# A change to a kernel

A Trainium2 kernel in raw Bass. Each change is traced through the code before it is run; then its result is given, and at the end why.

## The inputs

From the reference program:

~~~python
D_MODEL = 1024
BATCH = 1
SEQ = 1024
DEPTH = 1
D_MIX = D_MODEL
D_PLE = 256
DA = D_MIX // 2
HA = 4
DA_V = DA // HA
DA_QK = DA_V // 2
DB = D_MIX - DA
HB = 16
DB_H = DB // HB
D_IN = 3 * DA + 3 * DB
GRID_W = 64
WIN_R = 8
WIN_C = 16
Q_COLS = 16
K_COLS = 32
ROPE_THETA = 10000.0
EPS = 1e-6
Q_BLOCK = 128
NEG = -1e30
N_GROUPS = 4
EXPERTS_PER_GROUP = 8
N_EXPERTS = N_GROUPS * EXPERTS_PER_GROUP
TOP_K = 2
D_EXPERT = 512
MOE_BLOCK = 128
DEPTH_2 = 2
CHUNK = 64
D_MIX_2 = D_MODEL
D_RET = D_MIX_2 // 2
D_SB = D_MIX_2 - D_RET
RET_HEADS = 4
RET_HEAD_DIM = D_RET // RET_HEADS
SB_HEADS = 8
SB_HEAD_DIM = D_SB // SB_HEADS
ROPE_BASE = 10000.0
ADA_SCALE = 0.2
SPLIT_SIZES = [D_RET] * 4 + [D_SB] * 4
D_IN_2 = sum(SPLIT_SIZES)
_drawn_inputs = setup_inputs
def setup_inputs(seed=0):
    out = dict(first_inputs(seed))
    for name, value in second_inputs(seed + 1).items():
        if name != "x":
            out[name + "_2"] = value
    return out
def setup_inputs(seed=0):
    import zlib
    import numpy as np
    out = dict(_drawn_inputs(seed))
    spreads = {}
    factors = {'g_qa': 2.821,
     'g_ka': 2.707,
     'lam_q1': 2.734,
     'lam_k2': 6.045,
     'g_sub': 3.097,
     'g_qb': 8.0,
     'g_kb': 8.0,
     'rpb': 3.646,
     'g_ffn': 2.7,
     'g_plg': 8.0,
     'g_ple': 6.71,
     'norm_g_2': 8.0,
     'b_ada_2': 4.494,
     'final_g_2': 2.797}
    for name, (base, spread) in spreads.items():
        noise = np.random.default_rng([zlib.crc32(name.encode()), seed]).standard_normal(out[name].shape)
        drawn = base * np.exp(spread * noise) if base else spread * noise
        out[name] = __import__('jax').numpy.asarray(drawn.astype(out[name].dtype))
    for name, factor in factors.items():
        out[name] = (out[name] * factor).astype(out[name].dtype)
    return out
~~~

## The kernel

This version passes the check below. Parts that the changes do not touch are left out, as marked.

~~~python
import concourse.bass as bass
import numpy as np
from concourse import mybir
from contextlib import ExitStack
F = mybir.dt.float32
R = mybir.dt.float32r
BF = mybir.dt.bfloat16
I32 = mybir.dt.int32
ACT = mybir.ActivationFunctionType
ALU = mybir.AluOpType
X = mybir.AxisListType.X
P = 128
SEQ = 1024
DM = 1024
NT = SEQ // P
KT = DM // P
CH = 512
EPS = 1e-6
BIG = 1e30
class Scope:
    def __init__(self, nc, tag, stack):
        self.nc, self.tag, self.stack = nc, tag, stack
# ... lines 23 to 27 left out
    def sb(self, name, shape, dt=F):
        return self.stack.enter_context(self.nc.sbuf_tensor(f"{self.tag}_{name}", shape, dt))
    def sem(self, name):
        self.handles.append(self.nc.alloc_semaphore(name=f"{self.tag}_{name}"))
        return self.handles[-1]
    def pool_sem(self, name):
        return self.nc.alloc_semaphore(name=f"{self.tag}_{name}")
    def sems(self, name, n):
        return [self.sem(f"{name}{i}") for i in range(n)]
# ... lines 37 to 45 left out
def dense_phase(nc, k, tag, src, w, dst, kinds, gain=None, shift=None, rope=None, head=None,
                head_gain=None, resid=None, gate=None, times=None, order=None, after=None, turned=None, begun=False, begin=None, final=None, opening=None):
    C = len(kinds)
    order = order or list(range(C))
    kinds = [kinds[o] for o in order]
    head = head and [head[o] for o in order]
    head_gain = {c: head_gain[o] for c, o in enumerate(order) if head_gain and o in head_gain}
    norm = gain is not None
# ... lines 54 to 59 stand in the diff
        return NT * sum(flags[:c])
    def columns(c):
        return slice(order[c] * CH, (order[c] + 1) * CH)
    with ExitStack() as stack:
        s = Scope(nc, tag, stack)
        x = k.x
        xh = s.sb("xh", [P, KT, SEQ], R)
        xl = s.sb("xl", [P, KT, SEQ], R)
        raw = [k.early, s.sb("raw", [P, KT, CH])]
        wh, wl = k.w_split if begun or begin else [s.sb(n, [P, 2, KT, CH], R) for n in ("wh", "wl")]
        SPLITS, DONE = C + 1 if begin else C, KT if begun else 0
# ... lines 71 to 74 left out
        raw_loaded, stored, extra_loaded = (s.sems(n, 2) for n in ("raw_loaded", "stored", "extra_loaded"))
# ... lines 76 to 79 left out
        w_hi, w_lo, product, out_ready = (s.sem(n) for n in ("w_hi", "w_lo", "product", "out_ready"))
        t_hi, t_lo = s.sem("t_hi"), s.sem("t_lo")
        rows, consts = [], []
        if norm:
            junk = s.sb("junk", [P, DM], BF)
            ss, ms, sd, rs = (s.sb(n, [P, NT]) for n in ("ss", "ms", "sd", "rs"))
            gain_b, shift_b = k.rows
            if not begun:
                rows.append((gain_b[:], row_to_all(gain, DM)))
# ... lines 89 to 97 stand in the diff
                                   "hd_gained", "hd_cos", "hd_sin"))
            if any(has_rope):
                RD = rope[2]
                cos_t = s.sb("cos", [P, NT, RD // 2])
                sin_t = s.sb("sin", [P, NT, RD])
                consts.append((cos_t[:], rope[0].rearrange("(t p) d -> p t d", p=P)))
                consts.append((sin_t[:], rope[1].rearrange("(t p) d -> p t d", p=P)))
            hg = {}
            for c, row in head_gain.items():
                hg[c] = s.sb(f"hg{c}", [P, head[c]])
# ... lines 108 to 118 stand in the diff
                consts.append((gate_b[:], row_to_all(gate, DM)))
        if final is not None:
            FB = 3
            fx = [k.x[0], k.x[1], k.rows[1]]
            consts.append((k.rows[0][:], row_to_all(final[0], DM)))
            f_junk = s.sb("f_junk", [P, DM], BF)
            f_ss, f_ms, f_sd, f_rs = (s.sb(n, [P, NT]) for n in ("f_ss", "f_ms", "f_sd", "f_rs"))
            f_loaded, f_saved = s.pool_sems("f_loaded", FB), s.sems("f_saved", FB)
            f_squared, f_meaned, f_rooted, f_inverted, f_ready = (s.sem(n) for n in (
# ... lines 128 to 132 left out
        def _(sp):
# ... lines 134 to 142 left out
            def load_extra(c, t, p):
                rows = bass.ds(t * P, P)
                sp.dma_start(rt[p][:], resid[rows, columns(c)]).then_inc(extra_loaded[p], 16)
                if times is not None:
                    sp.dma_start(tt[p][:], times[rows, columns(c)]).then_inc(extra_loaded[p], 16)
            def tile(c, t, p, ahead):
                sp.wait_ge(out_ready, c * NT + t + 1)
                sp.dma_start(dst[bass.ds(t * P, P), columns(c)], out[p][:]).then_inc(stored[p], 16)
                if extras and ahead is not None:
                    load_extra(*ahead, p)
            def save(t):
                sp.wait_ge(f_ready, t + 1)
                sp.dma_start(final[1][t * P:(t + 1) * P, :], fx[t % FB][:]).then_inc(f_saved[t % FB], 16)
# ... lines 156 to 162 stand in the diff
                    sp.dma_start(raw[c % 2][:], w_v[:, :, columns(c + 2)]).then_inc(raw_loaded[c % 2], 16)
                elif c + 2 == C and after is not None:
                    sp.wait_ge(w_lo, KT * (C - 1) - DONE)
                    load_early(sp, k, *after)
                if final is not None and c + 1 == C:
# ... lines 168 to 175 left out
                    continue
                with sp.Fori(0, NT // 2 - 1) as j:
                    for p in range(2):
                        tile(c, 2 * j + p, p, (c, 2 * j + p + 2))
# ... lines 180 to 186 stand in the diff
                if not begun:
                    pool.dma_start(x[p][:, 0:NK * P], src[p * P:(p + 1) * P, 0:NK * P]).then_inc(x_loaded[p], 16)
            with pool.Fori(0, NT // 2 - 1) as j:
# ... lines 190 to 192 left out
            if final is not None:
# ... lines 194 to 210 left out
        def _(act):
# ... lines 212 to 222 left out
            def take(t, p):
                act.wait_ge(x_turned, t + 1)
                act.copy(xh[:, 0:NK, bass.ds(t * P, P)], psT[p][:, 0:NK * P].rearrange("p (k n) -> p k n", k=NK)).then_inc(x_hi, 1)
            def take_turned(half):
                if turned is not None:
                    cols = slice(half * CH, (half + 1) * CH)
                    act.copy(xh[:, NK:, cols], turned[:, :, cols]).then_inc(t_hi, 1)
# ... lines 230 to 238 stand in the diff
                    else:
                        act.activation(out[p][:], k.ps[:, 2 + p, :], ACT.Silu).then_inc(out_ready, 1)
                elif is_head[c]:
                    act.copy(y[p][:], k.ps[:, 2 + p, :]).then_inc(h_val, 1)
                    if has_norm[c]:
                        act.activation(y2[p][:], k.ps[:, 2 + p, :], ACT.Square).then_inc(hd_sq, 1)
                        n = before(has_norm, c) + t
                        act.wait_ge(hd_ms, n + 1)
                        G = CH // head[c]
                        act.activation(hsd[:, 0:G], hms[:, 0:G], ACT.Sqrt).then_inc(hd_sd, 1)
                elif kind == "gated":
                    if not isinstance(t, int) or c * NT + t > 0:
                        act.wait_ge(mid_done, c * NT + t)
                    act.activation(sg[:], k.ps[:, 2 + p, :], ACT.Sigmoid).then_inc(sg_done, 1)
# ... lines 253 to 260 left out
                        scale(0, 0, 0)
                    split(0, kt)
            scale(1, 1, 0)
# ... lines 264 to 271 stand in the diff
                        act.activation(f_junk[:], fx[t % FB][:], ACT.Square, accum_out=f_ss[:, t:t + 1]).then_inc(f_squared, 1)
                        act.wait_ge(f_meaned, t + 1)
                        act.activation(f_sd[:, t:t + 1], f_ms[:, t:t + 1], ACT.Sqrt).then_inc(f_rooted, 1)
                    continue
                if c + 1 < C:
# ... lines 277 to 301 left out
        def _(dve):
# ... lines 303 to 321 left out
            def take(t, p):
                dve.wait_ge(x_hi, t + 1)
                cols = bass.ds(t * P, P)
                dve.tensor_tensor(xl[:, 0:NK, cols], psT[p][:, 0:NK * P].rearrange("p (k n) -> p k n", k=NK),
                                  xh[:, 0:NK, cols].bitcast(F), ALU.subtract).then_inc(x_lo, 1)
            def take_turned(half):
                if turned is not None:
                    cols = slice(half * CH, (half + 1) * CH)
                    dve.wait_ge(t_hi, half + 1)
# ... lines 331 to 337 stand in the diff
                    dve.wait_ge(h_val, h + 1)
                    if has_norm[c]:
                        D = head[c]
# ... lines 341 to 343 left out
                        dve.tensor_reduce(hss[:, 0:G], y2[p][:].rearrange("p (g d) -> p g d", d=D), X,
                                          ALU.add).then_inc(hd_ss, 1)
# ... lines 346 to 361 left out
                    if has_rope[c]:
# ... lines 363 to 373 left out
                        dve.tensor_tensor(out[p][:], y2[p][:], z[p][:], ALU.add).then_inc(out_ready, 1)
                elif kinds[c] == "resid":
                    dve.wait_ge(extra_loaded[p], n_extra * (c * NT // 2 + j + 1))
                    dve.wait_ge(product, g + 1)
                    dve.wait_ge(stored[p], 16 * (c * NT // 2 + j))
# ... lines 379 to 395 stand in the diff
                dve.tensor_scalar(f_ms[:, one], f_ss[:, one], 1.0 / DM, EPS, ALU.mult, ALU.add).then_inc(f_meaned, 1)
                dve.wait_ge(f_rooted, t + 1)
                dve.reciprocal(f_rs[:, one], f_sd[:, one]).then_inc(f_inverted, 1)
                dve.wait_ge(f_inverted, t + 1)
                dve.scalar_tensor_tensor(out=fx[t % FB][:], in0=fx[t % FB][:], scalar=f_rs[:, one], in1=k.rows[0][:],
                                         op0=ALU.mult, op1=ALU.mult).then_inc(f_ready, 1)
            take_turned(0)
            if not begun:
                with dve.Fori(0, KT // 2) as kt:
# ... lines 405 to 449 left out
        def _(pe):
            def turn(t):
                p = t % 2
                if norm:
                    pe.wait_ge(x_ready, t + 1)
                else:
                    pe.wait_ge(x_loaded[p], 16 * (t // 2 + 1))
                if t >= 2:
                    pe.wait_ge(x_lo, t - 1)
                for kt in range(NK):
                    last = pe.transpose(psT[p][:, kt * P:(kt + 1) * P], x[p][:, kt * P:(kt + 1) * P], k.ident[:])
                last.then_inc(x_turned, 1)
            def multiply(c, b, t):
                p = t % 2
                for kt in range(KT):
                    if isinstance(c, int) and t == 0 and not begun:
                        pe.wait_ge(w_lo, kt + 1)
                    tok = slice(t * P, (t + 1) * P)
                    o = k.ps[:, 2 + p, :]
                    wb = [v[:, bass.ds(b, 1), kt, :].rearrange("p o n -> p (o n)") for v in (wh, wl)]
                    pe.matmul(o, xh[:, kt, tok], wb[0], start=(kt == 0), stop=False)
# ... lines 471 to 476 stand in the diff
            for t in range(NT):
                if t + 1 < NT:
                    turn(t + 1)
                pe.wait_ge(x_lo, t + 1)
                if t >= 2:
                    pe.wait_ge(out_ready, t - 1)
# ... lines 483 to 494 stand in the diff
THRESHOLDS = -(-SEQ // BR)
MAX_BLOCKS = SEQ * TOP_K // BR + N_EXPERTS + 1
LEAST_BLOCKS = N_EXPERTS
SPARE = -(-MAX_BLOCKS * BR // P)
LAYERS = 2
D_PLE = 256
def router_phase(nc, k, src, gain, w_rg, w_re, consts, logit_fold, token_ids, p_src, w_ple, g_ple, ple, ahead_of_experts):
# ... lines 502 to 505 left out
    with ExitStack() as stack:
# ... lines 507 to 511 left out
        HALF = P // 2
# ... lines 513 to 519 left out
        tok = s.sb("tok", [P, TOP_K, NT, 3], I32)
# ... lines 521 to 524 left out
        gmax, gsum, gate, kmax = (s.sb(n, [P, NT]) for n in ("gmax", "gsum", "gate", "kmax"))
# ... lines 526 to 529 left out
        top = [s.sb(f"top{i}", [P, NT]) for i in range(2)]
# ... lines 531 to 536 left out
        place, mine = (s.sb(n, [P, NT, N_EXPERTS]) for n in ("place", "mine"))
# ... lines 538 to 607 left out
        def _(act):
# ... lines 609 to 614 left out
            def take(t, p):
                act.wait_ge(x_turned, t + 1)
                if t >= 2:
                    act.wait_ge(halved, t - 1)
                act.copy(xt[p][:], psT[p]).then_inc(x_out, 1)
# ... lines 620 to 649 left out
        def _(pe):
            def turn(t):
                pe.wait_ge(x_ready, t + 1)
                if t >= 2:
                    pe.wait_ge(x_out, t - 1)
                for kt in range(KT):
                    last = pe.transpose(psT[t % 2][:, kt * P:(kt + 1) * P], x[t % XB][:, kt::KT], k.ident[:])
                last.then_inc(x_turned, 1)
# ... lines 658 to 673 left out
            def half_logits(t):
# ... lines 675 to 677 left out
                for kt in range(KT):
                    part = slice(kt % 2 * HALF, (kt % 2 + 1) * HALF)
# ... lines 680 to 823 left out
    half = j % 2
# ... lines 825 to 830 left out
def expert_phase(nc, k, w1, w3, w2, h, after):
    HK = KT // 2
    YK = D_EXPERT // P
# ... lines 834 to 840 left out
        wh, wy = k.w_up, k.w_down
# ... lines 842 to 854 left out
        idx_loaded, row_loaded, gathered, stored = (s.pool_sem(n) for n in ("idx_loaded", "row_loaded", "gathered", "stored"))
# ... lines 856 to 1058 left out
HA, DQK, DV = 4, 64, 128
LAM_INIT = 0.8 - 0.6
def diff_attention_phase(nc, k, proj, dst, lams, g_sub, rpb, c, w_ada, b_ada, norm_g, mod):
    TILES = HA * NT
    with ExitStack() as stack:
# ... lines 1064 to 1077 left out
        sq, ms, sd, rs = (s.sb(n, [P, TILES]) for n in ("sq", "ms", "sd", "rs"))
# ... lines 1079 to 1084 left out
        psO = k.ps[:, 6, 0:DV]
        consts_loaded, loaded = s.sem("consts_loaded"), s.sems("loaded", 3)
        turned, taken, lowered = s.sem("turned"), s.sem("taken"), s.sem("lowered")
# ... lines 1088 to 1090 left out
        did, dots_done, edots_done, ms_done, sd_done, final, stored = (s.sem(n) for n in (
            "did", "dots_done", "edots_done", "ms_done", "sd_done", "final", "stored"))
# ... lines 1093 to 1096 left out
        GP, SPAN = P // GROUPS, 3 * DM * LAYERS // HA
        QN = SPAN // GROUPS
# ... lines 1099 to 1101 left out
        psM = k.ps[:, 7, 0:QN]
# ... lines 1103 to 1120 left out
            def load(i, first):
                sp.dma_start((qk_raw[0], qk_raw[1], v[first[i] // DV % HA % 2])[i][:], proj[:, bass.ds(first[i], DV)].rearrange("(t p) d -> p t d", p=P)
                             ).then_inc(loaded[i], 16)
# ... lines 1124 to 1204 left out
            def turn(h, g):
                i, b = divmod(g, 2)
                pe.wait_ge(loaded[i], 16 * (h + 1))
                if g > 1 and h == 0:
                    pe.wait_ge(lowered, g - 1)
                for q in range(4):
                    last = pe.transpose(psT[b][:, q * P:(q + 1) * P], qk_raw[i][:, 4 * b + q, :], k.ident[:])
                last.then_inc(turned, 1)
# ... lines 1213 to 1373 left out
HB, DB_H, GRID, ROWS, WIN_R, WIN_C = 16, 32, 64, 16, 8, 16
# ... lines 1375 to 1392 left out
    half = WIN_C // 2
    last = GRID - WIN_C
# ... lines 1395 to 1401 left out
def neighbourhood_phase(nc, k, proj, consts, after):
    Q0, K0, V0 = 3 * 512, 4 * 512, 5 * 512
    QC = 4 * DB_H
    with ExitStack() as stack:
# ... lines 1406 to 1408 left out
        PR = PC // GRID
# ... lines 1410 to 1423 left out
        own = s.sb("own", [P, QC])
# ... lines 1425 to 1428 left out
        psO, psR = ([k.ps[:, 6 + a, i * GRID:(i + 1) * GRID] for a in range(2)] for i in range(2))
        psP = [k.ps[:, 2 + a, 0:PC] for a in range(2)]
        consts_loaded, loaded, v_loaded, bias_loaded = s.sem("consts_loaded"), s.sems("loaded", 2), s.sems("v_loaded", 2), s.sems("bias_loaded", 2)
        spared, lowered, low_cleared = s.sem("spared"), s.sem("lowered"), s.sem("low_cleared")
        cleared, turned, taken = (s.sem(n) for n in ("cleared", "turned", "taken"))
# ... lines 1434 to 1485 left out
            def turn(q, j):
                i, m = divmod(j, PIECES // 2)
                if m == 0:
                    pe.wait_ge(loaded[i], 16 * (q + 1))
                if PIECES * q + j > 1:
                    pe.wait_ge(lowered, PIECES * q + j - 1)
                for n in range(2):
                    last = pe.transpose(psP[j % 2][:, n * P:(n + 1) * P], raw[i][:, 2 * m + n, :], k.ident[:])
                last.then_inc(turned, 1)
# ... lines 1495 to 1526 left out
        def _(act):
            act.preload_act_table(ACT.Exp)
            def take_high(q, j):
# ... lines 1530 to 1536 left out
                for h in range(4):
                    part = slice(h * DB_H, (h + 1) * DB_H)
# ... lines 1539 to 1549 left out
            def take(g):
                act.wait_ge(e_turned, 2 * g + 1)
                if g > 0:
                    act.wait_ge(multiplied, g)
                act.copy(eT[0][:], psT[0]).then_inc(eT_ready, 1)
# ... lines 1555 to 1573 left out
        def _(dve):
# ... lines 1575 to 1582 left out
            def take(g):
                dve.wait_ge(e_turned, 2 * g + 2)
                dve.wait_ge(eT_ready, 2 * g + 1)
                dve.tensor_copy(eT[1][:], psT[1]).then_inc(eT_ready, 1)
# ... lines 1587 to 1603 left out
            def take_low(q, j):
# ... lines 1605 to 1610 left out
                for h in range(4):
                    part, rows = slice(h * DB_H, (h + 1) * DB_H), slice(m * PR, (m + 1) * PR)
# ... lines 1613 to 1645 left out
HR, DR = 4, 128
def retention_phase(nc, k, tag, proj, dst, decay, q_decay, k_decay, tile_decay):
    RET = HR * DR
    with ExitStack() as stack:
# ... lines 1650 to 1663 left out
        loaded = [s.sems(f"loaded{p}", 2) for p in range(2)]
        v_loaded, g_loaded, consts_loaded, stored = (s.sem(n) for n in ("v_loaded", "g_loaded", "consts_loaded", "stored"))
        turned, taken, kd_done, scored, kv_done, qd_done, sm_done, state_done, product = (s.sem(n) for n in (
            "turned", "taken", "kd_done", "scored", "kv_done", "qd_done", "sm_done", "state_done", "product"))
        stats_done, moments_done, ms_done, rooted, inverted, shifted, normed, y_done = (s.sem(n) for n in (
# ... lines 1669 to 1671 left out
        def part(ap):
            return ap.rearrange("(t p) d -> p t d", p=P)
# ... lines 1674 to 1676 left out
        def _(sp):
            def load(h):
                for i in range(2):
                    first = h * DR + i * RET
                    sp.dma_start(raw[h % 2][i][:], part(proj[:, first:first + DR])).then_inc(loaded[h % 2][i], 16)
# ... lines 1682 to 1697 left out
        def _(pe):
            def turn(h):
                for i in range(2):
                    pe.wait_ge(loaded[h % 2][i], 16 * (h // 2 + 1))
                    for b in range(2):
                        if 4 * h + 2 * i + b >= 2:
                            pe.wait_ge(taken, 4 * h + 2 * i + b - 1)
                        for n in range(4):
                            last = pe.transpose(psT[b][:, n * P:(n + 1) * P], raw[h % 2][i][:, 4 * b + n, :], k.ident[:])
                        last.then_inc(turned, 1)
            def score(h):
                p, ch = h % 2, slice(h * DR, (h + 1) * DR)
# ... lines 1710 to 1723 left out
            def output(h):
                p, ch = h % 2, slice(h * DR, (h + 1) * DR)
# ... lines 1726 to 1746 left out
        def _(act):
            def take(h):
                p = h % 2
                for i in range(4):
                    act.wait_ge(turned, 4 * h + i + 1)
                    if h >= 2 and i == 0:
                        act.wait_ge(scored, 2 * (h - 1))
                        act.wait_ge(qd_done, h - 1)
                    act.copy((qT, kT)[i // 2][p][:, (i % 2) * CH:(i % 2 + 1) * CH], psT[i % 2]).then_inc(taken, 1)
                if h >= 2:
                    act.wait_ge(kv_done, (NT - 1) * (h - 1))
                act.activation(kd[p][:], raw[p][1][:].rearrange("p t d -> p (t d)"), ACT.Copy, scale=k_dec[:, h:h + 1]).then_inc(kd_done, 1)
# ... lines 1759 to 1778 left out
        def _(dve):
            def decayed(h):
# ... lines 1781 to 1783 left out
                def tiles(ap):
# ... lines 1785 to 1820 left out
            def gated(u, h, a, b):
                p, ch = h % 2, slice(h * DR, (h + 1) * DR)
# ... lines 1823 to 1835 left out
                    decayed(2)
                    gated(1, *PARTS[1])
                    decayed(3)
# ... lines 1839 to 1870 stand in the diff
        def off(n):
            return max(P * UNITS[n][2] - CH * UNITS[n][1], 0)
        def cols(n):
            return slice(off(n), CH)
        def first(n):
            return UNITS[n][2] == 4 * UNITS[n][1] + 3
        def last(n):
            return UNITS[n][2] == 0
        def halves_before(n):
            return sum(last(m) for m in range(n))
        def carries_upto(n):
            return sum(not last(m) for m in range(n + 1))
# ... lines 1883 to 1902 stand in the diff
            else:
                engine.wait_ge(carried, carries_upto(n))
        @block.sync
        def _(sp):
            def load(pair):
                for i in (1, 0):
                    first_col = S0 + i * SB + pair * 2 * DS
                    sp.dma_start(raw[i][:], part(proj[:, first_col:first_col + 2 * DS])).then_inc(loaded[i], 16)
            load(0)
            for i, of in enumerate(consts):
                sp.dma_start(con[:, i, :], of).then_inc(con_loaded, 16)
# ... lines 1914 to 1930 stand in the diff
                i, b = (1 - group // 2), 1 - group % 2
                pe.wait_ge(loaded[i], 16 * (pair + 1))
                for t in range(4):
                    end = pe.transpose(bank[:, t * P:(t + 1) * P], raw[i][:, 4 * b + t, :], k.ident[:])
                end.then_inc(turned, 1)
            def score(n):
                pair, half, s = UNITS[n]
                p = pair % 2
                pe.wait_ge(lowered, 4 * (pair + 1))
# ... lines 1940 to 1943 left out
                for i, (kk, qq) in enumerate(((k_hi, q_hi), (k_lo, q_hi), (k_hi, q_lo))):
                    for a in range(2):
                        head = slice(a * DS, (a + 1) * DS)
                        end = pe.matmul(psZ[n % 2][:, a, cols(n)], kk[p][head, ks], qq[p][head, qs],
                                        start=(i == 0), stop=(i == 2 and not diagonal))
                if diagonal:
                    for a in range(2):
                        end = pe.matmul(psZ[n % 2][:, a, off(n):off(n) + P], ident_r[:], mask_r[:], start=False, stop=True)
                end.then_inc(scored, 1)
            def add_up(n):
# ... lines 1954 to 1960 left out
                for a in range(2):
                    end = pe.matmul(psT[:, a, cols(n)], upto_r[:], lo[n % 2][:, a, cols(n)], start=False, stop=True,
                                    skip_group_check=True)
                end.then_inc(summed, 1)
            def carry(n):
# ... lines 1966 to 1968 left out
                for i, part_ in enumerate((hi, lo)):
                    for a in range(2):
                        end = pe.matmul(psT[:, a, cols(n)], past_r[:], part_[n % 2][:, a, cols(n)], start=False, stop=(i == 1),
                                        skip_group_check=True)
                end.then_inc(carried, 1)
            def multiply(n):
                pair, half, s = UNITS[n]
                pe.wait_ge(w_done, n + 1)
                if n == 0:
                    pe.wait_ge(v_loaded, 16)
                if first(n) and n > 0:
                    pe.wait_ge(o_taken, halves_before(n))
                for a in range(2):
                    ch = (2 * pair + a) * DS
# ... lines 1983 to 1993 stand in the diff
            for n in range(3):
                score(n)
            for n in range(N):
                add_up(n)
                if n > 0:
# ... lines 1999 to 2014 stand in the diff
                to, b = (k_hi, q_hi)[group // 2][pair % 2], 1 - group % 2
                act.wait_ge(turned, 4 * pair + group + 1)
                if pair >= 2:
                    act.wait_ge(scored, PER * (pair - 1))
                act.activation(to[:, b * CH:(b + 1) * CH], bank, ACT.Copy,
                               scale=1.0 if group < 2 else DS ** -0.5).then_inc(taken, 1)
            def copy_z(n):
                if 0 <= n < N:
# ... lines 2023 to 2036 left out
            def high(n):
                if n < N:
# ... lines 2039 to 2041 left out
                    act.copy(hi[n % 2][:, 1, cols(n)], soft[n % 2][:, 1, cols(n)]).then_inc(hi1_done, 1)
            def weights(n):
# ... lines 2044 to 2054 stand in the diff
                if group == 1:
                    act.wait_ge(con_loaded, 48)
                    for i, to in enumerate((mask_r, upto_r, past_r)):
                        act.copy(to[:], con[:, i, :]).then_inc(con_done, 1)
                    act.copy(ident_r[:], k.ident[:]).then_inc(con_done, 1)
# ... lines 2060 to 2062 left out
            log(0)
            high(0)
            for n in range(N):
# ... lines 2066 to 2078 stand in the diff
                b = 1 - group % 2
                dve.wait_ge(taken, 4 * pair + group + 1)
                if pair >= 2:
                    dve.wait_ge(scored, PER * (pair - 1))
                to, of = ((k_lo, k_hi), (q_lo, q_hi))[group // 2]
                half = slice(b * CH, (b + 1) * CH)
                dve.scalar_tensor_tensor(out=to[pair % 2][:, half], in0=bank, scalar=1.0 if group < 2 else DS ** -0.5,
                                         in1=of[pair % 2][:, half].bitcast(F), op0=ALU.mult, op1=ALU.subtract).then_inc(lowered, 1)
# ... lines 2087 to 2092 left out
            def soften(n):
# ... lines 2094 to 2099 left out
                dve.tensor_copy(hi[n % 2][:, 0, cols(n)], soft[n % 2][:, 0, cols(n)]).then_inc(hi0_done, 1)
            def split(n):
                dve.wait_ge(hi0_done, n + 1)
                dve.wait_ge(hi1_done, n + 1)
                dve.tensor_tensor(lo[n % 2][:, :, cols(n)], soft[n % 2][:, :, cols(n)], hi[n % 2][:, :, cols(n)].bitcast(F),
                                  ALU.subtract).then_inc(lo_done, 1)
            def weigh(n):
                dve.wait_ge(summed, n + 1)
# ... lines 2108 to 2120 stand in the diff
            soften(0)
            cap(1)
            split(0)
            for n in range(N):
                weigh(n)
                if n + 1 < N:
                    soften(n + 1)
# ... lines 2128 to 2139 stand in the diff
    with ExitStack() as stack:
        k = Shared()
        k.ps = stack.enter_context(nc.psum_tensor("ps", [P, 8, CH], F))
        k.early, k.early_loads = stack.enter_context(nc.sbuf_tensor("early", [P, KT, CH], F)), 0
        k.early_loaded = stack.enter_context(nc.semaphore("early_loaded"))
        k.x = [stack.enter_context(nc.sbuf_tensor(f"x{p}", [P, DM], F)) for p in range(2)]
        k.rows = [stack.enter_context(nc.sbuf_tensor(f"rows{p}", [P, DM], F)) for p in range(2)]
        k.x_begun = [stack.enter_context(nc.semaphore(f"x_begun{p}")) for p in range(2)]
        k.rows_begun, k.begun_loads = stack.enter_context(nc.semaphore("rows_begun")), 0
        k.ident = stack.enter_context(nc.sbuf_tensor("ident", [P, P], F))
# ... lines 2150 to 2158 left out
        proj, att, h3, h4, h5 = (scratch(n, [SEQ, w]) for n, w in (
            ("proj", 6 * CH), ("att", DM), ("h3", DM), ("h4", DM), ("h5", DM)))
        h1 = scratch("h1", [SEQ + P, DM])
        ple, proj2, y, mod = scratch("ple", [SEQ, DM]), scratch("proj2", [SEQ, 8 * CH]), scratch("y", [SEQ, DM]), scratch("mod", [LAYERS, 3, DM])
# ... lines 2163 to 2167 left out
        diff_attention_phase(nc, k, proj, att, [a[n][0] for n in ("lam_q1", "lam_k1", "lam_q2", "lam_k2")],
                             a["g_sub"][0], a["rpb"][0], a["c_2"][0], a["w_ada_2"], a["b_ada_2"], a["norm_g_2"], mod)
# ... lines 2170 to 2173 left out
        def first_expert(sp):
            for j in range(4):
                load_up(sp, k, a["w1"][0], a["w3"][0], slice(0, 1), j)
            for j in range(2):
                load_down(sp, k, a["w2"][0], slice(0, 1), j)
        experts = ExitStack()
        k.w_up = [experts.enter_context(nc.sbuf_tensor(f"w_up{j}", [P, KT // 2, CH], F)) for j in range(4)]
        k.w_down = [experts.enter_context(nc.sbuf_tensor(f"w_down{j}", [P, D_EXPERT // P // 2, DM], F)) for j in range(2)]
        k.up_loaded = [stack.enter_context(nc.semaphore(f"up_loaded{j}")) for j in range(4)]
        k.down_loaded = [stack.enter_context(nc.semaphore(f"down_loaded{j}")) for j in range(2)]
        router_phase(nc, k, h1, a["g_ffn"][0], a["w_rg"][0], a["w_re"][0], a["router"], a["logit_fold"], a["token_ids"],
# ... lines 2185 to 2206 stand in the diff
def rope_table(dim):
    inv = (10000.0 ** (-np.arange(0, dim, 2, dtype=np.float32) / dim)).astype(np.float32)
    angle = (np.arange(SEQ, dtype=np.float32)[:, None] * inv[None, :]).astype(np.float32)
    return np.cos(angle), np.concatenate([-np.sin(angle), np.sin(angle)], axis=1)
def shape_constants():
    f = np.float32
    c = {"ident": np.eye(P, dtype=f), "triangle": np.triu(np.ones((P, P), f), 1)}
# ... lines 2214 to 2220 left out
    half, logit = np.arange(P)[:, None] % (P // 2), np.arange(N_GROUPS + N_EXPERTS)[None, :]
# ... lines 2222 to 2248 left out
~~~

## The check

Each version is built for the chip and then run in the instruction-level simulator with its race detector on. The run must end, and the outputs must be finite and agree with the reference within bounds. A version can fail by a data race, a semaphore race, a deadlock, NaN or inf, wrong values, a read of memory that it has not written, or a refusal by the build. The simulator fills memory that was never written with NaN and refuses most reads of bytes that still belong to an earlier tile.

## Change 1, to the kernel above

~~~diff
--- before.py
+++ after.py
@@ -54,6 +54,8 @@
     has_norm = [q in ("norm", "normrope") for q in kinds]
     has_rope = [q in ("normrope", "rope") for q in kinds]
     is_head = [a or b for a, b in zip(has_norm, has_rope)]
+    plain = ("copy", "silu", "silu_T")
+    stored_chunks = C - (kinds[-1] == "silu_T")
     extras = resid is not None
     NK = KT if turned is None else KT - turned.shape[1]
     def before(flags, c):
@@ -89,9 +91,10 @@
                 if shift is not None:
                     rows.append((shift_b[:], row_to_all(shift, DM)))
         if any(is_head):
-            y = [s.sb(f"y{p}", [P, CH]) for p in range(2)]
-            y2 = [s.sb(f"sq{p}", [P, CH]) for p in range(2)]
-            z = [s.sb(f"z{p}", [P, CH]) for p in range(2)]
+            if kinds[-1] == "silu_T":
+                y, y2, z = ([k.gT[:, i, p * CH:(p + 1) * CH] for p in range(2)] for i in range(3))
+            else:
+                y, y2, z = ([s.sb(f"{n}{p}", [P, CH]) for p in range(2)] for n in ("y", "sq", "z"))
             hss, hms, hsd, hrs = (s.sb(n, [P, 16]) for n in ("hss", "hms", "hsd", "hrs"))
             h_val, hd_sq, hd_ss, hd_ms, hd_sd, hd_rs, hd_scaled, hd_gained, hd_cos, hd_sin = (
                 s.sem(n) for n in ("h_val", "hd_sq", "hd_ss", "hd_ms", "hd_sd", "hd_rs", "hd_scaled",
@@ -108,11 +111,10 @@
                 consts.append((hg[c][:], row_to_all(row, head[c])))
         if extras:
             rt = [s.sb(f"rt{p}", [P, CH]) for p in range(2)]
-            mid = [s.sb(f"mid{p}", [P, CH]) for p in range(2)]
             mid_done = s.sem("mid_done")
             if times is not None:
-                tt = [s.sb(f"tt{p}", [P, CH]) for p in range(2)]
-                sg = s.sb("sg", [P, CH])
+                tt = [k.gT[:, 0, p * CH:(p + 1) * CH] for p in range(2)]
+                sg = k.gT[:, 1, :CH]
                 sg_done = s.sem("sg_done")
             if gate is not None:
                 gate_b = s.sb("gate", [P, DM])
@@ -156,7 +158,7 @@
             if extras:
                 for p in range(2):
                     load_extra(0, p, p)
-            for c in range(C):
+            for c in range(stored_chunks):
                 if c + 2 < C:
                     if KT * (c + 1) > DONE:
                         sp.wait_ge(w_lo, KT * (c + 1) - DONE)
@@ -180,7 +182,7 @@
                 for p in range(2):
                     tile(c, NT - 2 + p, p, (c + 1, p) if c + 1 < C else None)
             for p in range(2):
-                sp.wait_ge(stored[p], 16 * C * NT // 2)
+                sp.wait_ge(stored[p], 16 * stored_chunks * NT // 2)
         @block.gpsimd
         def _(pool):
             for p in range(2):
@@ -230,9 +232,12 @@
             def post(c, t, p, j):
                 kind = kinds[c]
                 act.wait_ge(product, c * NT + t + 1)
-                if kind in ("copy", "silu"):
-                    if c > 0 and kinds[c - 1] not in ("copy", "silu"):
+                if kind in plain:
+                    if c > 0 and kinds[c - 1] not in plain:
                         act.wait_ge(out_ready, c * NT)
+                    if kind == "silu_T":
+                        act.activation(k.gT[:, t // 2, t % 2 * CH:(t % 2 + 1) * CH], k.ps[:, 2 + p, :], ACT.Silu).then_inc(out_ready, 1)
+                        return
                     act.wait_ge(stored[p], 16 * (c * NT // 2 + j))
                     if kind == "copy":
                         act.copy(out[p][:], k.ps[:, 2 + p, :]).then_inc(out_ready, 1)
@@ -264,8 +269,12 @@
             take(0, 0)
             take_turned(1)
             for c in range(C):
-                if kinds[c] == "silu":
+                if kinds[c] in ("silu", "silu_T") and kinds[c - 1] not in ("silu", "silu_T"):
                     act.preload_act_table(ACT.Silu)
+                if kinds[c] == "silu_T":
+                    for t in range(NT):
+                        post(c, t, t % 2, t // 2)
+                    continue
                 if final is not None and c + 1 == C:
                     for t in range(NT):
                         act.wait_ge(f_loaded[t % FB], 16 * (t // FB + 1))
@@ -331,7 +340,7 @@
                     dve.tensor_tensor(xl[:, NK:, cols], turned[:, :, cols], xh[:, NK:, cols].bitcast(F), ALU.subtract).then_inc(t_lo, 1)
             def post(c, t, p, j):
                 g = c * NT + t
-                if c > 0 and kinds[c] not in ("copy", "silu") and kinds[c - 1] in ("copy", "silu"):
+                if c > 0 and kinds[c] not in plain and kinds[c - 1] in plain:
                     dve.wait_ge(out_ready, c * NT)
                 if is_head[c]:
                     n, r, h = before(has_norm, c) + t, before(has_rope, c) + t, before(is_head, c) + t
@@ -379,17 +388,17 @@
                     if gate is None:
                         dve.tensor_tensor(out[p][:], k.ps[:, 2 + p, :], rt[p][:], ALU.add).then_inc(out_ready, 1)
                     else:
-                        dve.tensor_tensor(mid[p][:], k.ps[:, 2 + p, :], gate_b[:, columns(c)],
+                        dve.tensor_tensor(out[p][:], k.ps[:, 2 + p, :], gate_b[:, columns(c)],
                                           ALU.mult).then_inc(mid_done, 1)
                         dve.wait_ge(mid_done, g + 1)
-                        dve.tensor_tensor(out[p][:], mid[p][:], rt[p][:], ALU.add).then_inc(out_ready, 1)
+                        dve.tensor_tensor(out[p][:], out[p][:], rt[p][:], ALU.add).then_inc(out_ready, 1)
                 elif kinds[c] == "gated":
                     dve.wait_ge(extra_loaded[p], n_extra * (c * NT // 2 + j + 1))
                     dve.wait_ge(sg_done, g + 1)
                     dve.wait_ge(stored[p], 16 * (c * NT // 2 + j))
-                    dve.tensor_tensor(mid[p][:], sg[:], tt[p][:], ALU.mult).then_inc(mid_done, 1)
+                    dve.tensor_tensor(out[p][:], sg[:], tt[p][:], ALU.mult).then_inc(mid_done, 1)
                     dve.wait_ge(mid_done, g + 1)
-                    dve.tensor_tensor(out[p][:], mid[p][:], rt[p][:], ALU.add).then_inc(out_ready, 1)
+                    dve.tensor_tensor(out[p][:], out[p][:], rt[p][:], ALU.add).then_inc(out_ready, 1)
             def normalise(t):
                 one = slice(t, t + 1)
                 dve.wait_ge(f_squared, t + 1)
@@ -471,6 +480,14 @@
                     pe.matmul(o, xh[:, kt, tok], wb[1], start=False, stop=False)
                     last = pe.matmul(o, xl[:, kt, tok], wb[0], start=False, stop=(kt == KT - 1))
                 last.then_inc(product, 1)
+            def multiply_turned(c, t):
+                o = k.ps[:, 2 + t % 2, :]
+                ch, tok = slice(t // 2 * P, (t // 2 + 1) * P), slice(t % 2 * CH, (t % 2 + 1) * CH)
+                for kt in range(KT):
+                    pe.matmul(o, wh[:, c % 2, kt, ch], xh[:, kt, tok], start=(kt == 0), stop=False)
+                    pe.matmul(o, wl[:, c % 2, kt, ch], xh[:, kt, tok], start=False, stop=False)
+                    last = pe.matmul(o, wh[:, c % 2, kt, ch], xl[:, kt, tok], start=False, stop=(kt == KT - 1))
+                last.then_inc(product, 1)
             if opening is not None:
                 pe.wait_ge(k.ident_loaded, 16)
             turn(0)
@@ -483,12 +500,17 @@
                 if turned is not None and t % (NT // 2) == 0:
                     pe.wait_ge(t_lo, 2 * t // NT + 1)
                 multiply(0, 0, t)
-            with pe.Fori(1, C) as c:
+            with pe.Fori(1, stored_chunks) as c:
                 pe.wait_ge(w_lo, c * KT + KT - DONE)
                 b = pe.snap(c % 2)
                 for t in range(NT):
                     pe.wait_ge(out_ready, c * NT + t - 1)
                     multiply(c, b, t)
+            for c in range(stored_chunks, C):
+                pe.wait_ge(w_lo, c * KT + KT - DONE)
+                for t in range(NT):
+                    pe.wait_ge(out_ready, c * NT + t - 1)
+                    multiply_turned(c, t)
 N_GROUPS, PER_GROUP, TOP_K, D_EXPERT = 4, 8, 2, 512
 N_EXPERTS = N_GROUPS * PER_GROUP
 BR = 96
@@ -1839,32 +1861,30 @@
             gated(len(PARTS) - 1, *PARTS[-1])
 HS, DS = 8, 64
 Z_TOP = 40.0
-def stick_breaking_phase(nc, k, tag, proj, dst, consts, after):
-    S0, SB, Y0 = 4 * HR * DR, HS * DS, HR * DR
+def stick_breaking_phase(nc, k, tag, proj, consts, after):
+    S0, SB = 4 * HR * DR, HS * DS
     UNITS = [(pair, half, s) for pair in range(HS // 2) for half in (1, 0) for s in range(4 * half + 3, -1, -1)]
     N = len(UNITS)
     PER = N // (HS // 2)
     with ExitStack() as stack:
         s_ = Scope(nc, tag, stack)
         raw = [s_.sb(f"raw{i}", [P, NT, 2 * DS]) for i in range(2)]
-        v, g = s_.sb("v", [P, NT, SB]), s_.sb("g", [P, NT, SB])
+        v = s_.sb("v", [P, NT, SB])
         q_hi, q_lo, k_hi, k_lo = ([s_.sb(f"{n}{p}", [P, SEQ], R) for p in range(2)] for n in ("q_hi", "q_lo", "k_hi", "k_lo"))
         z = [s_.sb(f"z{p}", [P, 2, CH]) for p in range(3)]
         soft, w = ([s_.sb(f"{n}{p}", [P, 2, CH]) for p in range(2)] for n in ("soft", "w"))
         hi, lo = ([s_.sb(f"{n}{p}", [P, 2, CH], R) for p in range(2)] for n in ("hi", "lo"))
-        oT = [s_.sb(f"oT{p}", [P, CH]) for p in range(2)]
-        y = s_.sb("y", [P, NT, SB])
         con = s_.sb("con", [P, 3, P])
         mask_r, upto_r, past_r, ident_r = (s_.sb(n, [P, P], R) for n in ("mask_r", "upto_r", "past_r", "ident_r"))
         psZ = [k.ps[:, 2 * p:2 * p + 2, :] for p in range(2)]
         psT = k.ps[:, 4:6, :]
         psO = k.ps[:, 6, :]
         psM = k.ps[:, 7, :]
-        loaded, v_loaded, g_loaded, con_loaded, stored = s_.sems("loaded", 2), s_.sem("v_loaded"), s_.sem("g_loaded"), s_.sem("con_loaded"), s_.sem("stored")
+        loaded, v_loaded, con_loaded = s_.sems("loaded", 2), s_.sem("v_loaded"), s_.sem("con_loaded")
         con_done, turned, taken, lowered, scored, copied, capped, exped, logged, softed = (s_.sem(n) for n in (
             "con_done", "turned", "taken", "lowered", "scored", "copied", "capped", "exped", "logged", "softed"))
-        hi0_done, hi1_done, lo_done, summed, carried, weighed, w_done, product, o_taken, o_turned, y_done = (s_.sem(n) for n in (
-            "hi0_done", "hi1_done", "lo_done", "summed", "carried", "weighed", "w_done", "product", "o_taken", "o_turned", "y_done"))
+        hi0_done, hi1_done, lo_done, summed, carried, weighed, w_done, product, o_taken = (s_.sem(n) for n in (
+            "hi0_done", "hi1_done", "lo_done", "summed", "carried", "weighed", "w_done", "product", "o_taken"))
         block = s_.block()
         def part(ap):
             return ap.rearrange("(t p) d -> p t d", p=P)
@@ -1883,20 +1903,10 @@
         def misc(n):
             pair, place = n // PER, n % PER
             if place in (3, 4, 5, 6) and pair + 1 < HS // 2:
-                return "turn", pair + 1, place - 3
-            if place == 9:
-                return "rows", 2 * pair, None
-            if place == 1 and pair > 0:
-                return "rows", 2 * pair - 1, None
+                return pair + 1, place - 3
             return None
         def turns_before(n):
-            return 4 + sum(misc(m) is not None and misc(m)[0] == "turn" for m in range(n))
-        def rows_before(n):
-            return sum(misc(m) is not None and misc(m)[0] == "rows" for m in range(n))
-        def wait_misc_free(engine, n):
-            engine.wait_ge(lowered, turns_before(n))
-            if rows_before(n):
-                engine.wait_ge(y_done, rows_before(n))
+            return 4 + sum(misc(m) is not None for m in range(n))
         def wait_split_free(engine, n):
             if last(n):
                 engine.wait_ge(summed, n + 1)
@@ -1914,17 +1924,10 @@
             sp.dma_start(v[:], part(proj[:, S0 + 2 * SB:S0 + 3 * SB])).then_inc(v_loaded, 16)
             sp.wait_ge(turned, 4)
             load(1)
-            sp.dma_start(g[:], part(proj[:, S0 + 3 * SB:S0 + 4 * SB])).then_inc(g_loaded, 16)
             load_early(sp, k, *after)
-            for i in range(HS):
-                pair, half = i // 2, 1 - i % 2
-                if i % 2 and pair + 2 < HS // 2:
-                    sp.wait_ge(turned, 4 * (pair + 2))
-                    load(pair + 2)
-                sp.wait_ge(y_done, i + 1)
-                tiles, ch = slice(4 * half, 4 * half + 4), slice(pair * 2 * DS, (pair + 1) * 2 * DS)
-                sp.dma_start(part(dst[:, Y0:Y0 + SB])[:, tiles, ch], y[:, tiles, ch]).then_inc(stored, 16)
-            sp.wait_ge(stored, 16 * HS)
+            for pair in range(2, HS // 2):
+                sp.wait_ge(turned, 4 * pair)
+                load(pair)
         @block.tensor
         def _(pe):
             def turn(pair, group, bank):
@@ -1983,11 +1986,6 @@
                     end = pe.matmul(psO[a * DS:(a + 1) * DS, cols(n)], v[:, s, ch:ch + DS], w[n % 2][:, a, cols(n)],
                                     start=first(n), stop=last(n), skip_group_check=True)
                 end.then_inc(product, 1)
-            def rows(i):
-                pe.wait_ge(o_taken, i + 1)
-                for t in range(4):
-                    end = pe.transpose(psM[:, t * P:(t + 1) * P], oT[i % 2][:, t * P:(t + 1) * P], k.ident[:])
-                end.then_inc(o_turned, 1)
             for group in range(4):
                 turn(0, group, psZ[group // 2][:, group % 2, :])
             pe.wait_ge(con_done, 4)
@@ -1999,16 +1997,11 @@
                     multiply(n - 1)
                 carry(n)
                 if misc(n) is not None:
-                    wait_misc_free(pe, n)
-                    if misc(n)[0] == "turn":
-                        turn(misc(n)[1], misc(n)[2], psM)
-                    else:
-                        rows(misc(n)[1])
+                    pe.wait_ge(lowered, turns_before(n))
+                    turn(*misc(n), psM)
                 if n + 3 < N:
                     score(n + 3)
             multiply(N - 1)
-            pe.wait_ge(y_done, HS - 1)
-            rows(HS - 1)
         @block.scalar
         def _(act):
             def take(pair, group, bank):
@@ -2044,11 +2037,6 @@
                 ap = w[n % 2][:, :, cols(n)]
                 act.wait_ge(weighed, n + 1)
                 act.activation(ap, ap, ACT.Exp).then_inc(w_done, 1)
-            def take_o(i, n):
-                act.wait_ge(product, n + 1)
-                if i >= 2:
-                    act.wait_ge(o_turned, i - 1)
-                act.copy(oT[i % 2][:], psO).then_inc(o_taken, 1)
             act.preload_act_table_set("natural_log_exp_and_others")
             for group in range(4):
                 take(0, group, psZ[group // 2][:, group % 2, :])
@@ -2066,13 +2054,10 @@
                 exp(n + 1)
                 log(n + 1)
                 copy_z(n + 2)
-                if n > 0 and last(n - 1):
-                    take_o(halves_before(n) - 1, n - 1)
                 weights(n)
                 high(n + 1)
-                if misc(n) is not None and misc(n)[0] == "turn":
-                    take(misc(n)[1], misc(n)[2], psM)
-            take_o(HS - 1, N - 1)
+                if misc(n) is not None:
+                    take(*misc(n), psM)
         @block.vector
         def _(dve):
             def lower(pair, group, bank):
@@ -2108,13 +2093,11 @@
                 if n >= 2:
                     dve.wait_ge(product, n - 1)
                 dve.tensor_tensor(w[n % 2][:, :, cols(n)], z[n % 3][:, :, cols(n)], psT[:, :, cols(n)], ALU.subtract).then_inc(weighed, 1)
-            def rows(i):
+            def gate_o(i, n):
                 pair, half = i // 2, 1 - i % 2
-                dve.wait_ge(o_turned, i + 1)
-                if i == 0:
-                    dve.wait_ge(g_loaded, 16)
-                tiles, ch = slice(4 * half, 4 * half + 4), slice(pair * 2 * DS, (pair + 1) * 2 * DS)
-                dve.tensor_tensor(y[:, tiles, ch], psM.rearrange("p (t d) -> p t d", d=P), g[:, tiles, ch], ALU.mult).then_inc(y_done, 1)
+                dve.wait_ge(product, n + 1)
+                own = k.gT[:, pair, half * CH:(half + 1) * CH]
+                dve.tensor_tensor(own, psO, own, ALU.mult).then_inc(o_taken, 1)
             for group in range(4):
                 lower(0, group, psZ[group // 2][:, group % 2, :])
             cap(0)
@@ -2128,12 +2111,11 @@
                 cap(n + 2)
                 if n + 1 < N:
                     split(n + 1)
+                if n > 0 and last(n - 1):
+                    gate_o(halves_before(n) - 1, n - 1)
                 if misc(n) is not None:
-                    if misc(n)[0] == "turn":
-                        lower(misc(n)[1], misc(n)[2], psM)
-                    else:
-                        rows(misc(n)[1])
-            rows(HS - 1)
+                    lower(*misc(n), psM)
+            gate_o(HS - 1, N - 1)
 class Shared:
     pass
 def build(nc, a, out):
@@ -2185,22 +2167,23 @@
                      a["p"][0, 0], a["w_ple"][0], a["g_ple"][0], ple, first_expert)
         expert_phase(nc, k, a["w1"][0], a["w3"][0], a["w2"][0], h1, after=(a["w_plg"][0], 0))
         experts.close()
+        k.gT = stack.enter_context(nc.sbuf_tensor("gT", [P, HS * DS // P, SEQ], F))
         joint = ExitStack()
         k.w_split = [joint.enter_context(nc.sbuf_tensor(n, [P, 2, KT, CH], R)) for n in ("wh", "wl")]
         dense_phase(nc, k, "ple_gate", h1, a["w_plg"][0], h3, ["gated"] * 2, gain=a["g_plg"][0], resid=h1, times=ple,
                     after=(a["w_in_2"][0], 2), begin=(mod[0, 1], mod[0, 0]))
         for l, (h_in, h_out) in enumerate(((h3, h4), (h4, h5))):
             dense_phase(nc, k, f"in{l}", h_in, a["w_in_2"][l], proj2,
-                        ["rope", "rope", "copy", "silu", "copy", "copy", "copy", "silu"],
+                        ["rope", "rope", "copy", "silu", "copy", "copy", "copy", "silu_T"],
                         gain=mod[l, 1], shift=mod[l, 0], rope=(a["cos_128"], a["sin_128"], DR),
                         order=[2, 0, 1, 4, 5, 6, 3, 7], begun=True)
             joint.close()
             retention_phase(nc, k, f"ret{l}", proj2, y, a["decay"], a["q_decay"], a["k_decay"], a["tile_decay"])
-            stick_breaking_phase(nc, k, f"stick{l}", proj2, y, (a["stick_mask"], a["stick_upto"], a["triangle"]),
+            stick_breaking_phase(nc, k, f"stick{l}", proj2, (a["stick_mask"], a["stick_upto"], a["triangle"]),
                                  after=(a["w_out_2"][l], 0))
             if l + 1 < LAYERS:
                 k.w_split = [joint.enter_context(nc.sbuf_tensor(f"{n}_{l}", [P, 2, KT, CH], R)) for n in ("wh", "wl")]
-            dense_phase(nc, k, f"out{l}", y, a["w_out_2"][l], h_out, ["resid"] * 2, resid=h_in, gate=mod[l, 2],
+            dense_phase(nc, k, f"out{l}", y, a["w_out_2"][l], h_out, ["resid"] * 2, resid=h_in, gate=mod[l, 2], turned=k.gT,
                         after=(a["w_in_2"][l + 1], 2) if l + 1 < LAYERS else None,
                         begin=(mod[l + 1, 1], mod[l + 1, 0]) if l + 1 < LAYERS else None,
                         final=(a["final_g_2"], out[0]) if l + 1 == LAYERS else None)
~~~

### Trace

1. Hunks in order.
 - Dense header: `plain` and `stored_chunks` are added.
 - Rope scratch `y, y2, z` moves into `k.gT` when the last kind is `silu_T`.
 - `mid` goes; `tt` and `sg` become views of `k.gT`.
 - The sync store loop and its final wait use `stored_chunks`.
 - ACT `post` gains a `silu_T` branch writing `k.gT`; the table preload and the chunk loop follow.
 - The DVE switch test uses `plain`; resid and gated work in place in `out[p]`.
 - PE gets `multiply_turned`, banks 2 and 3.
 - Stick phase: `g`, `oT`, `y`, the row transposes and the stores to `dst` go; `gate_o` multiplies `psO` (bank 6) into `k.gT`.
 - Build: `gT` [128, 4, 1024] is allocated; `out{l}` takes `turned=k.gT`.

2. Chunk order. For `in{l}`, order [2,0,1,4,5,6,3,7] gives kinds copy, rope, rope, copy, copy, copy, silu, silu_T. The permutation `kinds = [kinds[o] for o in order]` runs before `stored_chunks`, so `kinds[-1]` is silu_T and `stored_chunks` is 7. Other calls keep `stored_chunks = C`.

3. Sync loop. Chunks 0 to 6 are stored. At c=5, `c + 2 < C` is 7 < 8, so weights 7 still load; at c=6 `after` is None. The end wait is 16·7·4 = 448 per parity, and seven chunks of four stores of 16 give 448. No wait is orphaned.

4. PE for chunk 7. Fori runs 1..6, then c=7 waits `w_lo` at 56+8−8 = 56, slot 1. For t=0: channels 0:128, tokens 0:512, bank 2. For t=1: same channels, tokens 512:1024, bank 3. For t=7: channels 384:512, second half. The stationary operand is 128×128 and the moving one 128×512, both R, output one bank. Is the bank free? `out_ready` ≥ 56+t−1 means tile t−2 was evacuated: t=0 asks 55, t=7 asks 62. All of `xh` and `xl` were awaited during chunk 0.

5. ACT for chunk 7. It waits `product` ≥ 56+t+1 and writes `k.gT[:, t // 2, t % 2 * CH:...]`, matching the PE's block and token half. The Silu table stays from chunk 6. Its `continue` skips the `c + 1 < C` branch, which is false at c=7 anyway. DVE `post` matches no branch for silu_T, as with silu; the DVE outer loop is left out.

6. Could ACT overwrite rope scratch still in use? Scratch lies in gT blocks 0 to 2 and is used in chunks 1 and 2. At chunk 3, a copy after a rope, ACT runs `act.wait_ge(out_ready, c * NT)` = 24, reached only after the DVE's last `y2 + z` add. ACT is past this before chunk 7, so the overlap closes there. The generator builds three lists of two disjoint [128,512] views; i binds during each unpacking.

7. In-place `out[p]`. Gated: the DVE waits `extra_loaded`, `sg_done` and `stored[p]` before the first write into `out[p]`, then `mid_done` ≥ g+1 before reading it back. Resid with gate waits `extra_loaded`, `product` and `stored[p]` ahead of its first write. The store starts only at `out_ready`, raised by the second instruction. So neither an early store nor a stale same-engine read can occur. In `ple_gate`, `tt` takes gT block 0's two halves and `sg` block 1's first half, all disjoint; ACT rewrites `sg` only after `mid_done`.

8. Stick PSUM. Each pair has 8 units for half 1, then 4 for half 0, so PER = 12. Unit 7 is the first `last`. DVE iteration 8 calls `gate_o(0, 7)`, waiting `product` ≥ 8. PE iteration 9 runs `multiply(8)`, whose `first` makes it wait `o_taken` ≥ 1. Cycle? `multiply(7)` sits in PE iteration 8 and needs `w_done` 8, from ACT iteration 7 and DVE `weigh(7)`, all earlier. PE `add_up(9)` needs `split(9)`, which the DVE issued before `gate_o`. A middle trip: n=12, `gate_o(1, 11)` waits product 12, and `multiply(12)` waits `o_taken` 2. The last is `gate_o(7, 47)`, product 48, after `multiply(N - 1)`. No cycle appears.

9. `gate_o` operands: one PSUM input, one SBUF input, SBUF output, all F. The Trainium skill's PSUM page lets VectorE take at most one PSUM tensor input, so it is legal. Exact in-place reuse of `own` with two sources is element by element. The gate's columns S0+3·512 = 3584 are chunk 7; rows a·64+d of pair are channel pair·128+a·64+d, which is gT block `pair`. Half selects tokens half·512 on.

10. `psM` now carries only turns. At n=3 `turns_before` is 4, then 5, 6, 7; at n=15 it is 8. `lowered` is raised once per turn by the DVE, so each overwrite waits for the previous reader. Raw reload: pair 2 waits `turned` 8, pair 3 waits 12; all earlier transposes have then read `raw`. The removed `y_done`, `o_turned` and `g_loaded` leave no printed waiter.

11. `out{l}` input. `NK` = 8−4 = 4, so x loads columns 0:512 of `y`, written by retention, and blocks 4..7 come from gT, matching `w_out_2` rows 512 on. PE waits `t_lo` 1 at t=0 and 2 at t=4. All eight `gate_o` calls cover gT. Column halves 512+ of `y` and chunk 7 of `proj2` are written by nobody; printed reads (`S0 + 2 * SB` to 3·SB, `0:NK * P`) avoid them.

12. Phase order: the last `gate_o` has no waiter inside its block, and ACT of `out` reads gT next. The same holds for silu_T. That rests on the block's end, whose code is left out; no printed line skips it, and shared tensors `k.x` and `k.rows` already cross phases.

13. Space, per partition, against 229376−16384 = 212992. Shared: early 16384, x 8192, rows 8192, ident 512, gT 16384 = 49664. `out1`: wh/wl 65536, xh/xl 65536, raw 16384, rt 4096, out (declaration left out, taken as two tiles) 4096, gate 4096: 209408. With f_junk 2048 and four f statistics 128 it is 211584, leaving 1408. `out0` is 209408. `in{l}`: 49664+65536+65536+16384+4096 = 201216, plus junk and statistics 2176, head statistics 256, cos 2048, sin 4096 = 209792. `ple_gate`: 201216+2176+4096 = 207488. Every printed sum fits; unseen tensors could matter in `out1`. `gT` is entered on `stack` after `experts.close()` and before `joint`, so lifetimes nest.

14. Weighing: no certain fault was found. The riskiest new access is ACT's write of gT over rope scratch, closed by `act.wait_ge(out_ready, c * NT)` at chunk 3; the `psO` handover is closed by `o_taken`. The residual risk is a refusal for space in `out1`, or the unseen block end. The forecast is that the version passes.

Verdict before the run: it passes the check (chance of passing: 79 in 100).

### Result

The version passed the check. It also gave the right result on a Trainium2 chip.

## Why change 1 passed

A near version was refused by the build:

~~~text
AssertionError: ran out of SBUF while allocating tensor out0_gate (dt.float32[128, 1024]); need 4096B, have 3200B (base=226144, top=229344)
  line 2230, in kernel: build(nc, aps, out)
  line 2187, in build: dense_phase(nc, k, f"out{l}", y, a["w_out_2"][l], h_out, ["resid"] * 2, resid=h_in, gate=mod[l, 2], turned=k.gT,
  line 121, in dense_phase: gate_b = s.sb("gate", [P, DM])
  line 29, in sb: return self.stack.enter_context(self.nc.sbuf_tensor(f"{self.tag}_{name}", shape, dt))
~~~

From that version to this one:

~~~diff
--- before.py
+++ after.py
@@ -112,5 +112,4 @@
         if extras:
             rt = [s.sb(f"rt{p}", [P, CH]) for p in range(2)]
-            mid = [s.sb(f"mid{p}", [P, CH]) for p in range(2)]
             mid_done = s.sem("mid_done")
             if times is not None:
@@ -390,15 +389,15 @@
                         dve.tensor_tensor(out[p][:], k.ps[:, 2 + p, :], rt[p][:], ALU.add).then_inc(out_ready, 1)
                     else:
-                        dve.tensor_tensor(mid[p][:], k.ps[:, 2 + p, :], gate_b[:, columns(c)],
+                        dve.tensor_tensor(out[p][:], k.ps[:, 2 + p, :], gate_b[:, columns(c)],
                                           ALU.mult).then_inc(mid_done, 1)
                         dve.wait_ge(mid_done, g + 1)
-                        dve.tensor_tensor(out[p][:], mid[p][:], rt[p][:], ALU.add).then_inc(out_ready, 1)
+                        dve.tensor_tensor(out[p][:], out[p][:], rt[p][:], ALU.add).then_inc(out_ready, 1)
                 elif kinds[c] == "gated":
                     dve.wait_ge(extra_loaded[p], n_extra * (c * NT // 2 + j + 1))
                     dve.wait_ge(sg_done, g + 1)
                     dve.wait_ge(stored[p], 16 * (c * NT // 2 + j))
-                    dve.tensor_tensor(mid[p][:], sg[:], tt[p][:], ALU.mult).then_inc(mid_done, 1)
+                    dve.tensor_tensor(out[p][:], sg[:], tt[p][:], ALU.mult).then_inc(mid_done, 1)
                     dve.wait_ge(mid_done, g + 1)
-                    dve.tensor_tensor(out[p][:], mid[p][:], rt[p][:], ALU.add).then_inc(out_ready, 1)
+                    dve.tensor_tensor(out[p][:], out[p][:], rt[p][:], ALU.add).then_inc(out_ready, 1)
             def normalise(t):
                 one = slice(t, t + 1)
~~~

The tight place is SBUF space in the `out{l}` phases. `k.gT` keeps 4·1024·4 = 16384 bytes per partition alive there, beside 65536 for `wh`/`wl`, 65536 for `xh`/`xl`, and `gate_b`.

The near version still held `mid = [s.sb(f"mid{p}", [P, CH]) for p in range(2)]`, 4096 bytes. The message stops at `out0_gate`: base=226144, top=229344, 3200 left, 4096 needed, 896 short. Dropping `mid` puts the base at 222048, so `gate_b` ends at 226144 and 3200 remain. `out1` adds 2048 for `f_junk` and 128 of statistics; if its other tensors match, 1024 remain. The kernel before the change carried `mid` without `gT`.

The rule, that live tensors must fit under the printed top, comes from the message.

Reusing `out[p]` for the intermediate stays correct because `dve.wait_ge(stored[p], 16 * (c * NT // 2 + j))` precedes its first write, `dve.wait_ge(mid_done, g + 1)` orders the same-engine read, and the store waits for `out_ready`. Removing either wait was not run. The version's own chip run gave the right result.

The trace in hindsight. The forecast was right. Step 13 decided it, with step 7 for the in-place reuse. Step 13 is false in "against 229376": the message prints top=229344. Its `out0` sum before the gate, 209408−4096 = 205312, plus 16384 scratch gives 221696, where the message implies 222048, so 352 bytes are unprinted. "leaving 1408" is therefore false: 1408−32−352 = 1024, if `out1` shares those bytes. The step did not say that removing `mid` is what makes `out0` fit. Steps 12 and 13 leaned on left-out lines: the block's end and the `out` declaration. The build of this version settles the space doubt; the clean check settles the phase crossing for the simulated run.

To carry over. When a change keeps a large buffer alive into later phases, sum the live SBUF bytes of each such phase, find which removed buffer pays for it, and check that what now holds the removed buffer's data is waited free before its first write.
